# A change to a kernel

A Trainium2 kernel in raw Bass. Each change is traced through the code before it is run; then its result is given, and at the end why.

## The inputs

From the reference program:

~~~python
D_MODEL = 2048
BATCH = 1
SEQ = 256
DEPTH = 1
DEC_BATCH = 8
DEC_SEQ = 8
PAST_LEN = 256
PAGE_SIZE = 128
HEAD_DIM = 128
N_HEADS = D_MODEL // HEAD_DIM
N_ATT_HEADS = N_HEADS // 2
N_GDN_HEADS = N_HEADS - N_ATT_HEADS
W_ATT = N_ATT_HEADS * HEAD_DIM
W_GDN = N_GDN_HEADS * HEAD_DIM
D_IN = 3 * W_ATT + 4 * W_GDN + 2 * N_GDN_HEADS
MOBA_BLOCK = 256
MOBA_TOP_K = 3
Q_CHUNK = 16
GDN_CONV = 4
GDN_CHUNK = 64
D_FF = 256 * ((8 * D_MODEL // 3 + 255) // 256)
FFN_CONV = 3
NUM_BUCKETS = 32
MAX_DISTANCE = 128
EPS = 1e-6
NEG = -1e30
kernel_name = 'hymba_gdn_moba_convffn_step'
_drawn_inputs = setup_inputs
def setup_inputs(seed: int = 0) -> dict:
    key = jax.random.key(seed)
    ks = jax.random.split(key, 24)
    f32 = jnp.float32
    n_pages = PAST_LEN // PAGE_SIZE
    n_pool = (5 * DEC_BATCH * n_pages + 3) // 4
    def nrm(k, shape, s):
        return jax.random.normal(k, shape, f32) * s
    page_table = jax.random.permutation(ks[4], n_pool)[:DEC_BATCH * n_pages].reshape(DEC_BATCH, n_pages).astype(jnp.int32)
    dt = jnp.exp(jax.random.uniform(ks[12], (DEPTH, N_GDN_HEADS), f32, math.log(1e-3), math.log(1e-1)))
    return {
        'x_prompt': nrm(ks[0], (BATCH, SEQ, D_MODEL), 1.0),
        'x_sample': nrm(ks[1], (DEC_BATCH, DEC_SEQ, D_MODEL), 1.0),
        'cache_k': nrm(ks[2], (DEPTH, n_pool, PAGE_SIZE, N_ATT_HEADS, HEAD_DIM), 1.0),
        'cache_v': nrm(ks[3], (DEPTH, n_pool, PAGE_SIZE, N_ATT_HEADS, HEAD_DIM), 1.0),
        'page_table': page_table,
        'state_gdn': nrm(ks[5], (DEPTH, DEC_BATCH, N_GDN_HEADS, HEAD_DIM, HEAD_DIM), 0.1),
        'state_gdn_conv': nrm(ks[6], (DEPTH, DEC_BATCH, GDN_CONV - 1, 3 * W_GDN), 1.0),
        'state_ffn_conv': nrm(ks[7], (DEPTH, DEC_BATCH, FFN_CONV - 1, 2 * D_FF), 1.0),
        'rms_mix_w': 1.0 + nrm(ks[8], (DEPTH, D_MODEL), 0.02),
        'w_in': nrm(ks[9], (DEPTH, D_MODEL, D_IN), D_MODEL ** -0.5),
        'gdn_conv_w': nrm(ks[10], (DEPTH, GDN_CONV, 3 * W_GDN), GDN_CONV ** -0.5),
        'gdn_a_log': jnp.log(jax.random.uniform(ks[11], (DEPTH, N_GDN_HEADS), f32, 1.0, 16.0)),
        'gdn_dt_bias': dt + jnp.log(-jnp.expm1(-dt)),
        'gdn_norm_w': 1.0 + nrm(ks[13], (DEPTH, HEAD_DIM), 0.02),
        'w_out': nrm(ks[14], (DEPTH, D_MODEL, D_MODEL), D_MODEL ** -0.5),
        'rms_ffn_w': 1.0 + nrm(ks[15], (DEPTH, D_MODEL), 0.02),
        'w_up': nrm(ks[16], (DEPTH, D_MODEL, 2 * D_FF), D_MODEL ** -0.5),
        'ffn_conv_w': nrm(ks[17], (DEPTH, FFN_CONV, 2 * D_FF), FFN_CONV ** -0.5),
        'ffn_conv_b': nrm(ks[18], (DEPTH, 2 * D_FF), 0.02),
        'w_down': nrm(ks[19], (DEPTH, D_FF, D_MODEL), D_FF ** -0.5),
        'rel_bias': nrm(ks[20], (NUM_BUCKETS, N_ATT_HEADS), 0.5),
        'final_norm_w': 1.0 + nrm(ks[21], (D_MODEL,), 0.02),
    }
def setup_inputs(seed=0):
    import zlib
    import numpy as np
    out = dict(_drawn_inputs(seed))
    spreads = {}
    factors = {'gdn_norm_w': 6.364, 'rms_ffn_w': 2.745, 'ffn_conv_b': 4.121, 'final_norm_w': 2.765}
    for name, (base, spread) in spreads.items():
        noise = np.random.default_rng([zlib.crc32(name.encode()), seed]).standard_normal(out[name].shape)
        drawn = base * np.exp(spread * noise) if base else spread * noise
        out[name] = jnp.asarray(drawn.astype(out[name].dtype))
    for name, factor in factors.items():
        out[name] = (out[name] * factor).astype(out[name].dtype)
    return out
~~~

## The kernel

This version passes the check below. Parts that the changes do not touch are left out, as marked.

~~~python
import math
import numpy as np
import concourse.bass as bass
from concourse import mybir
F32 = mybir.dt.float32
F32R = mybir.dt.float32r
I32 = mybir.dt.int32
ACT = mybir.ActivationFunctionType
ALU = mybir.AluOpType
AX = mybir.AxisListType
P = 128
DM = 2048
KT = DM // P
SEQ, DB, DT = 256, 8, 8
NS = DB * DT
TOK = SEQ + NS
# ... lines 17 to 21 left out
NBK = 32
NEG = -1e30
EPS = 1e-6
SCALE = P ** -0.5
CQ = 4
CC = 256
RING = 4
BLK = 32
LEVELS = [1, 2, 4, 8, 16]
CONST_COLS = {}
def constants():
    i = np.arange(P)
    c, r = i[None, :], i[:, None]
    parts = {
        "ident": c == r,
        "ones": np.ones((P, P)),
        "upto": r <= c,
        "upto8": (r <= c) & (r // DT == c // DT),
        "same8": r // DT == c // DT,
        "negP": np.where(r <= c, 0.0, NEG),
        "neg8": np.where((r <= c) & (r // DT == c // DT), 0.0, NEG),
        "causal": np.where(c <= r, 0.0, NEG),
        "batch": (r // DT == np.arange(DB)[None, :]),
        "batch4": (r // DT % 4 == np.arange(4)[None, :]),
    }
    own = r % 32 // DT == np.arange(4)[None, :]
    parts["pick"] = np.broadcast_to(np.arange(33)[None, :] == 1, (P, 33))
# ... lines 49 to 54 stand in the diff
    parts["identB"] = cb == rb
    parts["blocks"] = c // BLK == r // BLK
    for s in LEVELS:
        parts[f"lev{s}"] = (rb // (2 * s) == cb // (2 * s)) & (rb // s != cb // s) & (rb < cb)
    m = np.arange(3 * P)
    n = np.maximum(2 * P - 1 - m, 0)
    nf = np.maximum(n, 1).astype(np.float32)
    half = NBK // 2
    large = half + (np.log(nf / np.float32(half)) / np.float32(math.log(128 / half)) * half).astype(np.int32)
    bucket = np.where(n < half, n, np.minimum(large, NBK - 1))
    parts["bucket"] = np.concatenate([bucket[None, :] == np.arange(NBK)[:, None], np.zeros((P - NBK, 3 * P))], 0)
    at = 0
    for k, v in parts.items():
        CONST_COLS[k] = (at, v.shape[1])
        at += v.shape[1]
    return np.concatenate([np.asarray(v, np.float32) for v in parts.values()], 1)
CONSTS = constants()
# ... lines 72 to 111 left out
ROOT_AT = 6
# ... lines 113 to 122 left out
def gdn_steps(g):
# ... lines 124 to 157 left out
    for j in range(2):
        s += [("P", "us", g, j)] + ([("V", "um", g, 1)] if j == 0 else [])
        for h in (2 * j, 2 * j + 1):
            s += (tail[:1] if h == 1 else []) + [("V", "us", g, h), ("G", "so", g, h)]
    if g:
        s += [("P", "gs"), ("A", "gs"), ("G", "gs")]
# ... lines 164 to 166 left out
def att_steps(g):
    s = [("G", "pk", g, 0), ("G", "pk", g, 1)]
    s = s + [("G", "hk", g)] if g else [("G", "hk", g)] + s
    s += [("V", "hk", g), ("P", "hb", g), ("V", "hb", g)]
    for t in range(3):
        s += [("P", "kv", g, t), ("A", "kv", g, t), ("G", "kv", g, t)]
    s += [("G", "pv", g, 2), ("G", "pv", g, 0), ("G", "pv", g, 1), ("G", "pv", g, 3)]
    s += [("P", "S", g, 0), ("V", "S", g, 0), ("A", "E", g, 0)]
    for h in range(4):
        if h < 3:
# ... lines 177 to 201 stand in the diff
def ffn_param_steps():
    s = []
    for r in range(5):
        s += [("P", "fp", r), ("A", "fp", r)]
    return s
# ... lines 207 to 217 stand in the diff
PACE = {"P": 0.85, "A": 1, "V": 1, "G": 1}
SPREAD = {"delta": 1.4, "attention": 1.25}
PARTS = 4
LO_LATER = 8
EARLY_A = ("hk", "hb", "pk", "pv", "kv")
def gdn_first(x, start):
    if x[1] in ("qs", "nr"):
# ... lines 225 to 231 left out
def schedule():
# ... lines 233 to 242 left out
    chain = [(x, ROOT_AT + 1) for x in scalar_steps()]
# ... lines 244 to 256 left out
    at, i = 0, 0
# ... lines 258 to 295 left out
    n, at = {}, {}
# ... lines 297 to 318 left out
def heads(ap, n):
    return ap[:, 0:4 * n].rearrange("p (h n) -> p h n", h=4)
def build(nc, I, O):
# ... lines 322 to 326 left out
        def put(self, name, shape, dt=F32):
            size = 4 * int(np.prod(shape[1:]))
            t = nc.alloc_sbuf_tensor_at(name, shape, dt, offset=self.at)
            self.at += -(-size // 64) * 64
            assert self.at <= top, (name, self.at - top)
            return t
# ... lines 333 to 340 left out
    cst = sp_.put("consts", [P, CONSTS.shape[1]])
    small = sp_.put("small", [P, 704])
# ... lines 343 to 347 left out
    reg = [m.put(f"reg{g}", [P, 12, TOK]) for g in range(2)]
    zz_at = m.at
    zz = m.put("z_gate", [P, 8, TOK])
    work_at = m.at
# ... lines 352 to 370 left out
    S = m.put("state", [P, 4, P])
# ... lines 372 to 389 left out
    ksq = nc.alloc_sbuf_tensor_at("k_squares", [P, 4, TOK], F32, offset=bv_at)
    ssm2 = nc.alloc_sbuf_tensor_at("state_s2", [P, DB, P], F32, offset=xx_at)
    upto_hi = [nc.alloc_sbuf_tensor_at(f"upto_g_hi{i}", [P, 4, P], F32R, offset=o) for i, o in ((0, dec0_at), (1, setat))]
    upto_lo = [nc.alloc_sbuf_tensor_at(f"upto_g_lo{i}", [P, 4, P], F32R, offset=o) for i, o in ((0, kb_at), (1, tk_at))]
    umask = nc.alloc_sbuf_tensor_at("u_mask", [P, 4, P], F32, offset=setat + 4 * 2048)
    w = Span(work_at)
# ... lines 396 to 400 left out
    r0.at = mixer_at + 2 * 4 * DM
# ... lines 402 to 404 left out
    abT = r0.put("ab_t", [P, TOK])
    rsb0 = r0.put("rb_rows", [P, 3 * P])
    a = Span(work_at)
    vt = a.put("v_tok", [P, 3, 4, P])
    kst_at = a.at
    pz = a.put("probs_z", [P, 2, 4 * (P + DT)])
# ... lines 411 to 428 stand in the diff
    fnewT = fm.put("ffn_new_t", [P, 2 * FT, 18])
    hf = fm.put("hid", [P, 2, 2, TOK])
    fue = fm.put("ffn_ext", [P, 2, 2, 338])
    sqb = fm.put("squares", [P, 2, 2, TOK])
    rs2 = fm.put("root", [P, TOK])
    assert fm.at <= zz_at
    frow = nc.alloc_sbuf_tensor_at("ffn_rows", [P, 20, P], F32, offset=zz_at)
    zhi = nc.alloc_sbuf_tensor_at("gated_hi", [P, 8, TOK], F32R, offset=mixer_at + 4 * 4 * TOK)
    zlo = nc.alloc_sbuf_tensor_at("gated_lo", [P, 8, TOK], F32R, offset=zz_at)
    fm = Span(work_at)
# ... lines 439 to 442 left out
    yo = nc.alloc_sbuf_tensor_at("y_rows", [P, 3, DM], F32, offset=yo_at)
# ... lines 444 to 447 left out
    psB = nc.alloc_psum_tensor("ps_small", [P, 4, 512], F32)
    b0, b1, b2, b3 = (psB[:, i, :] for i in range(4))
    def C(name, n=P, m_=None):
        at, width = CONST_COLS[name]
        return cst[0:n, at:at + (width if m_ is None else m_)]
    cols = {}
    at = 0
# ... lines 455 to 463 left out
    def diagonal(ap):
        return ap.rearrange("p (j x) -> p j x", j=4)[:, :, 0:P].rearrange("p j (h t) -> p j h t", h=4)[:, :, :, 0:DT]
# ... lines 466 to 485 left out
    done = {"P": sem("pe_step"), "V": sem("dve_step"), "A": sem("act_step"), "G": sem("pool_step")}
    link_sem = {"V": sem("dve_link"), "A": sem("act_link"), "G": sem("pool_link")}
# ... lines 488 to 492 left out
    rb_out, rb_copied, hk_in, kv_out = sem("rb_out"), sem("rb_copied"), sem("hankel_in"), [sem(f"kv_out{i}") for i in range(2)]
    pk_in = [sem(f"k_pages_in{i}") for i in range(2)]
# ... lines 495 to 500 left out
    fin = {k: sem("fin_" + k) for k in ("sq", "sqs", "ss", "ms", "mt", "mr", "r", "w", "t", "ev", "half", "x7", "y0", "y1", "out", "nt", "ne", "no")}
    links = {"V": 0, "A": 0, "G": 0}
    def link(e, E, ins):
        links[E] += 1
        ins.then_inc(link_sem[E], 1)
        e.wait_ge(link_sem[E], links[E])
    def after(e, *key):
        e.wait_ge(done[key[0]], TALLY[key])
# ... lines 509 to 519 left out
        at = 512 * (q if t < 2 else q % 2)
# ... lines 521 to 561 left out
    with block:
        @block.sync
        def _(sp):
            def load(slot, src, use):
                sp.dma_start(raw[:, slot], src).then_inc(raw_in[slot], 16)
            prompt = I["x_prompt"][0].rearrange("(t p) d -> p t d", p=P)
            sample = I["x_sample"].rearrange("b t d -> (b t) d")
            def x_quarter(q):
                cols_ = slice(512 * q, 512 * q + 512)
                sp.dma_start(xraw[:, 0:2, cols_], prompt[:, :, cols_]).then_inc(x_in[q], 16)
                if q == 0:
                    sp.dma_start(cst[:, 0:P], I["consts"][:, 0:P]).then_inc(ident_in, 16)
                sp.dma_start(xraw[0:NS, 2, cols_], sample[:, cols_]).then_inc(x_in[q], 16)
# ... lines 575 to 582 left out
            sp.dma_start(cst[:, P:], I["consts"][:, P:]).then_inc(consts_in, 16)
# ... lines 584 to 587 left out
            def up_source(i, q):
                pp_, kind, kq = q // 8, (q // 4) % 2, UP_ROWS[q % 4]
                rows = w_up[kq * CQ * P:(kq + 1) * CQ * P, :].rearrange("(k p) n -> p k n", p=P)
# ... lines 591 to 601 left out
            for it in range(NLOOP):
                for t in range(48):
                    half, q = t // 24, t % 24
# ... lines 605 to 623 left out
        def _(act):
            def finish(ins):
                ins.then_inc(done["A"], 1)
            def hi_part(c, slot, use):
                act.wait_ge(raw_in[slot], use * 16 + 16)
                if not isinstance(c, int) or c >= RING:
                    act.wait_ge(mm_done, c - RING + 1)
                act.activation(whi[:, slot], raw[:, slot], ACT.Copy).then_inc(hi_done, 1)
# ... lines 632 to 664 left out
            def step(x):
# ... lines 666 to 743 left out
                elif name == "o":
                    rows = out_rows(k[1])
                    after(act, "P", "os", *k)
                    finish(act.activation(bv[rows].rearrange("p h d -> p (h d)"), b2[rows], ACT.Copy))
                elif name == "oq":
                    rows = out_rows(k[1])
# ... lines 750 to 756 left out
                elif name == "kv":
# ... lines 758 to 764 left out
                    if 3 * g + t >= 2:
                        act.wait_ge(kv_out[t % 2 if g == 0 else (t + 1) % 2], 32 * ((3 * g + t) // 2))
                    if g == 1:
                        act.wait_ge(kv_out[t % 2], 32 * (1 if t == 1 else 2))
                    k_bank, v_bank = (b0, b1) if t == 1 else (b2, b3)
                    act.activation(kst[0:n, (3 * g + t) % 2].rearrange("p h d -> p (h d)"), k_bank[0:n], ACT.Copy)
                    finish(act.activation(vt[0:n, t].rearrange("p h d -> p (h d)"), v_bank[0:n], ACT.Copy))
                elif name == "E":
                    g, h = k
                    after(act, "V", "S", g, h)
                    s_ = sc[:, h % 2]
                    r_ = ast[:, h % 2]
                    act.activation(s_[:, 0:256], s_[:, 0:256], ACT.Exp, bias=r_[:, 0:1], accum_out=r_[:, 2:3])
                    finish(act.activation(s_[:, 256:384], s_[:, 256:384], ACT.Exp, bias=r_[:, 1:2], accum_out=r_[:, 3:4]))
                elif name == "T":
                    g, h = k
                    after(act, "P", "T", g, h)
                    finish(act.activation(pt[:, h % 2], b2[:, 0:384], ACT.Copy))
                elif name == "O":
# ... lines 784 to 792 stand in the diff
                    finish(act.activation(sc[:, q, 0:TOK], sc[:, q, 0:TOK], ACT.Exp, bias=ast[:, q, 0:1], accum_out=ast[:, q, 2:3]))
                elif name == "PT":
# ... lines 795 to 802 stand in the diff
                elif name == "OT":
# ... lines 804 to 814 stand in the diff
                    act.wait_ge(mm_done, FIRST["wg"])
                    after(act, "A", "OT", g, 1)
                    finish(act.activation(xhi[:, 4 * g:4 * g + 4, :], reg[g][:, 0:4, :], ACT.Copy))
                elif name == "fload":
                    act.wait_ge(mm_done, FIRST["wa0"])
                    act.dma_start(frow[0:88, 0:3, :], I["ffn_conv_w"][0].rearrange("m (f c) -> f m c", c=P)).then_inc(fl_in, 16)
                    act.dma_start(frow[0:88, 3, :], I["ffn_conv_b"][0].rearrange("(f c) -> f c", c=P)).then_inc(fl_in, 16)
# ... lines 822 to 824 left out
                elif name == "fp":
                    r = k[0]
                    after(act, "P", "fp", r)
                    finish(act.activation(pF[:, :, 4 * r:4 * r + 4].rearrange("p f j -> p j f"),
                                          psB[:, r % 2, 0:4 * 88].rearrange("p (j f) -> p j f", j=4), ACT.Copy))
# ... lines 830 to 887 left out
            def f_hi(wv, par, pair):
                act.wait_ge(f["h"], wv + 1)
                act.activation(hhi[:, par, 2 * pair:2 * pair + 2, :], hf[:, pair], ACT.Copy).then_inc(f["hhi"], 1)
# ... lines 891 to 902 left out
            for it in range(NLOOP):
                for t in range(48):
                    half, q = t // 24, t % 24
# ... lines 906 to 911 left out
            def new_rows_out(r):
                m_ = min(4, 18 - 4 * r)
                act.wait_ge(fin["nt"], r + 1)
                act.activation(frow[0:88, 4 * r:4 * r + m_, :],
                               psA[0:88, r % 4, 0:m_ * P].rearrange("p (j c) -> p j c", j=m_), ACT.Copy).then_inc(fin["ne"], 1)
# ... lines 917 to 925 left out
            def rows_of_y(q):
                for t in range(3):
                    rows = y_rows(t, q)
                    act.wait_ge(fin["t"], 3 * q + t + 1)
                    act.activation(yo[rows, t, y_cols(t, q)], psA[rows, t, :], ACT.Copy).then_inc(fin["ev"], 1)
# ... lines 931 to 954 left out
            act.activation(yo[:, 1, 0:1024], yo[:, 1, 0:1024], ACT.Copy, scale=root_).then_inc(fin["y1"], 1)
            act.activation(yo[:, 1, 1024:1536], yo[:, 1, 1024:1536], ACT.Copy, scale=root_)
            act.wait_ge(fin["t"], 11)
            act.activation(yo[:, 1, 1536:2048], psA[:, 1, :], ACT.Copy, scale=root_).then_inc(fin["y1"], 1)
        @block.vector
        def _(dve):
            def finish(ins):
                ins.then_inc(done["V"], 1)
            def chain(ins):
                link(dve, "V", ins)
            def tt(out, a_, b_, op):
                return dve.tensor_tensor(out, a_, b_, op)
            def lo_part(c, slot):
                dve.wait_ge(hi_done, c + 1)
                dve.tensor_tensor(wlo[:, slot], raw[:, slot], whi[:, slot].bitcast(F32), ALU.subtract).then_inc(lo_done, 1)
            def evac(n):
                name, p = PAIRS[n]
                bank = 2 * (n % 2)
# ... lines 973 to 980 left out
                if name[0] == "a":
# ... lines 982 to 985 left out
                    tt(reg[g][:, kind * 4 + h:kind * 4 + h + 2, :], two, over_heads(root1, 2), ALU.mult).then_inc(evac_done, 1)
# ... lines 987 to 1012 left out
            def add_pair(m_):
# ... lines 1014 to 1016 left out
                bank = 2 * (n % 2)
                k0 = 2 * out_pair(name, p)
                x = xres[:, k0:k0 + 2, :]
                tt(x, psA[:, bank:bank + 2, 0:TOK], x, ALU.add).then_inc(add_done, 1)
# ... lines 1021 to 1029 left out
            def step(x):
# ... lines 1031 to 1078 left out
                    dve.tensor_copy(sm("ab", P, 0, 32), b1[:, 0:32])
                    chain(dve.tensor_copy(sm("ab", NS, 32, 48), b1[0:NS, 32:48]))
# ... lines 1081 to 1225 left out
                elif name == "oc":
                    g, u = k
                    rows = out_rows(u)
# ... lines 1229 to 1246 left out
                elif name == "o1":
                    u = k[1]
                    rows = out_rows(u)
# ... lines 1250 to 1253 left out
                elif name == "o2":
                    u = k[1]
                    rows = out_rows(u)
# ... lines 1257 to 1273 left out
                elif name == "us":
# ... lines 1275 to 1281 left out
                    bank = h % 2 * 2
# ... lines 1283 to 1287 left out
                elif name == "hb":
# ... lines 1289 to 1297 left out
                    finish(tt(win, win, over_free(C("ownneg"), DT), ALU.add))
                elif name == "S":
                    g, h = k
                    after(dve, "P", "S", g, h)
                    s_ = sc[:, h % 2]
                    b_ = psB[:, h % 2, :]
                    if h == 0:
                        after(dve, "V", "hk", g)
                    dve.scalar_tensor_tensor(out=s_[:, 0:256], in0=b_[:, 0:256], scalar=SCALE, in1=bm[:, h, :],
                                             op0=ALU.mult, op1=ALU.add)
                    chain(dve.scalar_tensor_tensor(out=s_[:, 256:384], in0=b_[:, 256:384], scalar=SCALE,
                                                   in1=bm[:, h, P:2 * P], op0=ALU.mult, op1=ALU.add))
                    dve.tensor_reduce(ast[:, h % 2, 0:1], s_[:, 0:256], AX.X, ALU.max, negate=True)
                    finish(dve.tensor_reduce(ast[:, h % 2, 1:2], s_[:, 256:384], AX.X, ALU.max, negate=True))
                elif name == "N":
                    g, h = k
                    s_ = sc[:, h % 2]
                    after(dve, "A", "E", g, h)
                    r_ = ast[:, h % 2]
                    chain(dve.reciprocal(r_[:, 4:6], r_[:, 2:4]))
# ... lines 1318 to 1339 stand in the diff
                elif name == "SN":
                    q = k[1]
                    after(dve, "A", "SE", *k)
                    chain(dve.reciprocal(ast[:, q, 4:5], ast[:, q, 2:3]))
                    finish(dve.tensor_scalar(sc[:, q, 0:TOK], sc[:, q, 0:TOK], ast[:, q, 4:5], None, ALU.mult))
                elif name == "mg":
                    g = k[0]
                    after(dve, "A", "mg", g)
                    four = slice(4 * g, 4 * g + 4)
                    finish(tt(zlo[:, four, :], zz[:, four, :], zhi[:, four, :].bitcast(F32), ALU.subtract))
                elif name == "ma":
                    g = k[0]
                    after(dve, "A", "ma", g)
                    four = slice(4 * g, 4 * g + 4)
                    finish(tt(xlo[:, four, :], reg[g][:, 0:4, :], xhi[:, four, :].bitcast(F32), ALU.subtract))
# ... lines 1355 to 1387 left out
            def second_mean():
                dve.wait_ge(ssq2, 1)
                dve.tensor_scalar(rs2[:, :], b3[:, 0:TOK], 1.0 / DM, EPS, ALU.mult, ALU.add).then_inc(rms_v, 1)
# ... lines 1391 to 1444 left out
            def f_add(blk, d):
                dve.wait_ge(mm_done, down_start(blk) + d + 1)
                x = xres[:, 2 * d:2 * d + 2, :]
                bank = 2 * (d % 2)
                tt(x, psB[:, bank:bank + 2, 0:TOK], x, ALU.add).then_inc(f["add"], 1)
# ... lines 1450 to 1462 left out
            dve.memset(small[0:1, 0:1], 0.0).then_inc(f["add"], 2)
# ... lines 1464 to 1472 left out
            for it in range(NLOOP):
                for t in range(48):
                    half, q = t // 24, t % 24
# ... lines 1476 to 1505 left out
            for j in range(2):
                if j:
                    dve.wait_ge(mm_done, down_start(NB - 1) + 8)
                else:
                    dve.wait_ge(fin["half"], 1)
                tt(xres[:, 14 + j, :], psB[:, 2 + j, 0:TOK], xres[:, 14 + j, :], ALU.add).then_inc(fin["x7"], 1)
# ... lines 1512 to 1526 left out
            scale(every, 0, slice(0, 1024)).then_inc(fin["y0"], 1)
            scale(every, 0, slice(1024, 1536))
            dve.wait_ge(fin["t"], 10)
            scale(every, 0, slice(1536, 2048), psA[:, 0, :]).then_inc(fin["y0"], 1)
            scale(low, 2, slice(0, 1024)).then_inc(fin["y0"], 1)
            scale(high, 2, slice(0, 512))
            dve.wait_ge(fin["t"], 12)
            scale(high, 2, slice(512, 1024), psA[high, 2, :]).then_inc(fin["y0"], 1)
        @block.tensor
        def _(pe):
            def finish(ins):
                ins.then_inc(done["P"], 1)
# ... lines 1539 to 1555 left out
            def project(c):
# ... lines 1557 to 1573 left out
                bank = 2 * (n % 2)
# ... lines 1575 to 1582 left out
            def turn(out, in_, n):
                return pe.transpose(out, in_, C("ident", n, n))
# ... lines 1585 to 1591 left out
            def step(x):
# ... lines 1593 to 1623 left out
                elif name == "ab":
                    after(pe, "V", "wab")
                    after(pe, "V", "root")
                    for kk_ in range(KT):
                        at = 32 * (kk_ % 4)
                        ins = pe.matmul(b0[at:at + 32, 0:TOK], wabs[:, kk_, :], xres[:, kk_, :], start=kk_ < 4, stop=kk_ >= KT - 4,
                                        skip_group_check=True)
# ... lines 1631 to 1800 left out
                elif name == "ot":
                    n = unit(k[1])[0]
                    rows = out_rows(k[1])
# ... lines 1804 to 1836 left out
                elif name == "gs":
                    pe.wait_ge(new_done, 12)
                    after(pe, "V", "us", 1, 2)
                    rows = gnew[:, :, :].rearrange("p r f -> p (r f)")
# ... lines 1841 to 1863 left out
                elif name == "T":
                    g, h = k
                    after(pe, "V", "N", g, h)
                    if h == 0:
                        after(pe, "A", "kv", g, 2)
                    s_ = sc[:, h % 2]
                    turn(b2[:, 0:P], s_[:, 256:384], P)
                    turn(b2[:, P:2 * P], s_[:, 0:P], P)
                    finish(turn(b2[:, 2 * P:3 * P], s_[:, P:2 * P], P))
                elif name == "O":
                    g, h = k
                    after(pe, "A", "T", g, h)
                    if h:
                        after(pe, "A", "O", g, h - 1)
                    pe.matmul(b3[:, 0:SEQ], vt[:, 0, h, :], pt[:, h % 2, 0:SEQ], start=True, stop=False)
                    finish(pe.matmul(b3[:, P:SEQ], vt[:, 1, h, :], pt[:, h % 2, SEQ:SEQ + P], start=False, stop=True))
                elif name == "hb":
                    g = k[0]
                    after(pe, "V", "hk", g)
                    after(pe, *(("A", "OT", 0, 1) if g else ("V", "oz", 1, 2)))
                    if g == 0:
                        after(pe, "A", "gs")
# ... lines 1886 to 1926 stand in the diff
                    for j in range(4):
                        pe.wait_ge(pv_in[j], 32 * (2 * g + q + 1))
                        for i in range(2):
                            for h in range(4):
                                at = P * j + 32 * h
                                pe.matmul(b3[32 * h:32 * h + 32, 384:512], pz[:, i, at:at + 32], vp[:, j, i, h, :],
                                          start=j == 0 and i == 0, stop=False, skip_group_check=True)
                    for h in range(4):
                        ins = pe.matmul(b3[32 * h:32 * h + 32, 384:512], po[0:NS, 32 * h:32 * h + 32], vt[0:NS, 2, h, :],
                                        start=False, stop=True, skip_group_check=True)
# ... lines 1937 to 1943 stand in the diff
                    if r >= 2:
                        after(pe, "A", "fp", r - 2)
                    for j in range(4):
                        ins = turn(psB[:, r % 2, 88 * j:88 * j + 88], frow[0:88, 4 * r + j, :], 88)
                    finish(ins)
                else:
# ... lines 1950 to 1955 left out
            def up(c, blk, q):
# ... lines 1957 to 1964 left out
                bank = 2 * (pair % 2)
                products(c, q % RING, psA[:, bank:bank + 2, :], UP_ROWS[turn_] * CQ, turn_ == 0, turn_ == 3, xhi, xlo)
            def down(c, blk, d, par, first_tile=None):
# ... lines 1968 to 1971 left out
                bank = 2 * (d % 2)
# ... lines 1973 to 1979 left out
            for it in range(NLOOP):
                for t in range(48):
                    half, q = t // 24, t % 24
# ... lines 1983 to 2038 left out
        def _(pool):
            def finish(ins):
                ins.then_inc(done["G"], 1)
# ... lines 2042 to 2069 left out
            def step(x):
# ... lines 2071 to 2125 left out
                elif name == "so":
                    g, h = k
                    if h == 4:
                        after(pool, "V", "st", g, 1)
                        pool.dma_start(O["sp"][0, 0, 4 * g:4 * g + 4].rearrange("h d e -> d h e"), S[:, :, :]).then_inc(st_out, 16)
                    else:
                        after(pool, "V", "us", g, h)
                        head = STATE_HEADS[h]
                        pool.dma_start(O["ss"][0, :, 4 * g + head].rearrange("b d e -> d b e"), state(head)).then_inc(s_out[head], 16)
                elif name == "gs":
                    after(pool, "A", "gs")
                    rows_p = 72
                    gp_ = O["gcp"][0, 0].rearrange("r (f c) -> (r f) c", c=P)
                    gs_ = O["gcs"][0].rearrange("b r (f c) -> (b r f) c", c=P)
# ... lines 2140 to 2144 left out
                elif name == "rbcopy":
                    pool.wait_ge(rb_out, 16)
                    pool.dma_start(rb_copies, rb_dram.unsqueeze(1).broadcast_to([NH, P, 3 * P])).then_inc(rb_copied, 16)
                elif name == "hk":
                    g = k[0]
                    if g == 0:
                        pool.wait_ge(rb_copied, 16)
# ... lines 2152 to 2158 stand in the diff
                    g, t = k
                    n, c0 = unit(t)
                    after(pool, "A", "kv", g, t)
                    hs = slice(4 * g, 4 * g + 4)
                    for key, tile_ in (("k", kst[0:n, (3 * g + t) % 2]), ("v", vt[0:n, t])):
                        if t < 2:
                            out = O[key + "p"][0, 0, c0:c0 + n, hs]
                        else:
                            out = O[key + "s"][0, :, :, hs].rearrange("b t h d -> (b t) h d")
                        pool.dma_start(out, tile_).then_inc(kv_out[(3 * g + t) % 2], 16)
                elif name in ("pk", "pv"):
                    g, b = k
                    if (g, name, b) == (0, "pk", 0):
                        pool.wait_ge(pt_in, 16)
                    page = [pool.value_load(ptab[0:1, 2 * b + i:2 * b + i + 1], min_val=0, max_val=n_pool - 1) for i in range(2)]
# ... lines 2174 to 2180 stand in the diff
                        if b > 3 or g:
                            after(pool, "P", "PV", *((g, 0) if b > 3 else (0, 1)))
                        cache, tile_, arrived = I["cache_v"], vp, pv_in
                    if (g, name, b) == (0, "pk", 0):
                        after(pool, "V", "um", 1, 1)
                        pool.wait_ge(st_out, 32)
                    elif (g, name, b) == (0, "pv", 2):
                        pool.wait_ge(gs_out, 16 * 7)
                    elif (g, name, b) == (0, "pv", 0):
                        after(pool, "V", "us", 1, 3)
                        for i in range(4):
# ... lines 2192 to 2197 stand in the diff
                    g = k[0]
# ... lines 2199 to 2205 stand in the diff
                    for i in range(2):
                        pool.wait_ge(kv_out[i], 32 * 3)
                    finish(pool.memset(fue[:, :, :, 0:2], 0.0))
                else:
                    raise KeyError(x)
            def square_sum(p, squared, summed):
                pool.wait_ge(squared, p + 1)
# ... lines 2213 to 2216 left out
                    link(pool, "G", pool.tensor_tensor(two[:, 0, :], two[:, 0, :], two[:, 1, :], ALU.add))
# ... lines 2218 to 2266 left out
            for it in range(NLOOP):
                for t in range(48):
                    half, q = t // 24, t % 24
# ... lines 2270 to 2272 left out
            pool.dma_start(O["fcp"][0, 0].rearrange("r (f c) -> f r c", c=P), frow[0:88, 0:2, :]).then_inc(fin["no"], 16)
# ... lines 2274 to 2283 left out
            for i in range(2):
                        pool.wait_ge(kv_out[i], 32 * 3)
# ... lines 2286 to 2288 left out
_OUTS = [("yp", (1, SEQ, DM)), ("ys", (DB, DT, DM)), ("kp", (1, 1, SEQ, NH, P)), ("vp", (1, 1, SEQ, NH, P)),
# ... lines 2290 to 2292 left out
def kernel(**inputs):
# ... lines 2294 to 2298 left out
    I = {n[3:-5]: nc.dram_tensor(n, a.shape, mybir.dt.from_np(a.dtype), kind="ExternalInput").ap() for n, a in arrays.items()}
    O = {n: nc.dram_tensor(f"out_{n}_dram", s, F32, kind="ExternalOutput").ap() for n, s in _OUTS}
# ... lines 2301 to 2303 left out
~~~

## The check

Each version is built for the chip and then run in the instruction-level simulator with its race detector on. The run must end, and the outputs must be finite and agree with the reference within bounds. A version can fail by a data race, a semaphore race, a deadlock, NaN or inf, wrong values, a read of memory that it has not written, or a refusal by the build. The simulator fills memory that was never written with NaN and refuses most reads of bytes that still belong to an earlier tile. The race detector takes semaphore waits and drains, with what follows from them, as order. Queue order serves between TensorE's matmuls and transposes, except in the row-tile case below; on another engine it does not order a compute instruction's write after an earlier compute instruction's read, whatever the distance. It also counts as data races, when nothing orders them, two engines on one PSUM bank and 32-partition quadrant, reads included; two matmuls from different row tiles of one tiling mode into one bank and quadrant; and two Pool instructions in which different Q7 cores both read or both write the same 16 partitions, the cores being counted from each operand's start partition. A wait on an engine's compute instruction covers its earlier compute instructions. Most reads of SBUF or PSUM bytes last written under another tensor's name are refused, padding included.

## Change 1, to the kernel above

~~~diff
--- before.py
+++ after.py
@@ -49,6 +49,7 @@
     parts["norms8"] = r == 32 * (np.arange(8)[None, :] % 4) + np.arange(8)[None, :] // 4
     parts["rep8"] = r == np.arange(32)[None, :] % DT
     parts["own"] = own
+    parts["ownscale"] = np.where(own, SCALE, 0.0)
     parts["ownneg"] = np.where(own, 0.0, NEG)
     cb, rb = np.arange(BLK)[None, :], r % BLK
     parts["four16"] = np.arange(16)[None, :] == r % 32
@@ -177,25 +178,17 @@
             s += [("P", "S", g, h + 1), ("V", "S", g, h + 1)]
         s += [("V", "N", g, h), ("P", "T", g, h), ("A", "T", g, h)] + ([("A", "E", g, h + 1)] if h < 3 else [])
         s += [("P", "O", g, h), ("A", "O", g, h)]
-    s += [("P", "kt", g, 0), ("G", "qz", g), ("A", "kt", g, 0), ("V", "kt", g, 0), ("V", "qz", g, 0)]
-    soft = []
-    for q in range(2):
-        for b in range(4 * q, 4 * q + 4):
-            s += [("P", "SS", g, b)]
-            if b < DB - 2:
-                s += [("G", "pk", g, b + 2)]
-            s += soft[:1]
-            if b < DB - 1:
-                s += [("P", "kt", g, b + 1)] + soft[1:3] + [("A", "kt", g, b + 1), ("V", "kt", g, b + 1)]
-            soft = soft[3:]
-            if b == 3:
-                s += [("V", "SS", g, 0), ("V", "qz", g, 1), ("A", "SE", g, 0), ("V", "SN", g, 0)]
-                soft = [("P", "PT", g, 0), ("A", "PT", g, 0), None,
-                        ("P", "PV", g, 0), ("A", "PV", g, 0), None,
-                        ("P", "OT", g, 0), ("A", "OT", g, 0), None]
-            s = [x for x in s if x]
-            if ("P", "PV", g, 0) in s and ("G", "pv", g, 4) not in s:
-                s += [("G", "pv", g, 4 + j) for j in range(4)]
+    s += [("G", "qz", g), ("A", "qr", g, 0, 0), ("A", "qr", g, 0, 1)]
+    soft = {2: [("P", "PT", g, 0), ("A", "PT", g, 0)],
+            3: [("P", "PV", g, 0), ("A", "PV", g, 0), ("P", "OT", g, 0), ("A", "OT", g, 0)] + [("G", "pv", g, 4 + j) for j in range(4)]}
+    for p in range(DB // 2):
+        for b in (2 * p, 2 * p + 1):
+            s += [("V", "kt", g, b)] + ([("G", "pk", g, b + 2)] if b < DB - 2 else [])
+        if p == 2:
+            s += [("V", "SN", g, 0)]
+        s += [("P", "SS", g, p)] + soft.get(p, [])
+        if p == 1:
+            s += [("V", "SS", g, 0), ("A", "qr", g, 1, 0), ("A", "SE", g, 0), ("A", "qr", g, 1, 1)]
     s += [("V", "SS", g, 1), ("A", "SE", g, 1), ("V", "SN", g, 1), ("P", "PT", g, 1), ("A", "PT", g, 1), ("P", "PV", g, 1),
           ("A", "PV", g, 1), ("P", "OT", g, 1), ("A", "OT", g, 1)]
     return s
@@ -207,11 +200,11 @@
 LENGTH = {
     "P": {"nr": 14, "np": 6, "cg": 5, "kk": 12, "tk": 6, "tv": 6, "pl": 11, "dx": 13, "ph": 6, "dh": 9, "pf": 8, "df": 9, "u": 9,
           "os": 12, "ot": 6, "gs": 7,
-          "ks": 9, "us": 12, "sh": 11, "kv": 12, "S": 11, "O": 12, "kt": 10, "hb": 6, "SS": 6, "PT": 4, "PV": 16, "OT": 2, "ab": 30},
-    "A": {"sc2": 25, "sc5": 24, "ab": 10, "qs": 15, "nc": 8, "pl": 8, "o": 10, "oq": 3, "kv": 16, "E": 14, "SE": 9, "gs": 10, "kt": 8, "PT": 9, "fp": 22},
+          "ks": 9, "us": 12, "sh": 11, "kv": 12, "S": 11, "O": 12, "hb": 6, "SS": 13, "PT": 4, "PV": 16, "OT": 2, "ab": 30},
+    "A": {"sc2": 25, "sc5": 24, "ab": 10, "qs": 15, "nc": 8, "pl": 8, "o": 10, "oq": 3, "kv": 16, "E": 14, "SE": 9, "gs": 10, "qr": 16, "PT": 9, "fp": 22},
     "V": {"sc1": 11, "sc3": 50, "sc4": 15, "ss": 0, "gt": 5, "dm": 15, "dc": 1, "kk": 20, "kq": 9, "tk": 0, "bv": 0,
           "o2": 13, "oz": 1, "dx": 15, "dh": 4, "df": 17, "dg": 6, "ks": 8, "st": 0, "oc": 18, "o1": 0, "um": 0, "us": 33, "hk": 8,
-          "S": 16, "N": 9, "SS": 15, "SN": 7, "kt": 8, "hb": 12, "qz": 3},
+          "S": 16, "N": 9, "SS": 26, "SN": 7, "kt": 14, "hb": 12},
     "G": {"rn": 5, "or": 3, "so": 0, "si": 0, "gs": 0, "zm": 8, "zv": 0, "kv": 0, "pk": 0, "pv": 0, "hk": 110, "mk": 14, "xd": 0, "qz": 0},
 }
 AHEAD = {"P": 0, "A": -1, "V": -1, "G": -4}
@@ -411,18 +404,19 @@
     kst = nc.alloc_sbuf_tensor_at("k_tok", [P, 2, 4, P], F32, offset=kst_at)
     po = a.put("probs_own", [P, P])
     ktp_at = a.at
-    ktp = a.put("k_t_past", [P, 4, 2 * P])
+    a.put("k_t_past", [P, 4, 2 * P])
     bm = nc.alloc_sbuf_tensor_at("bias_q", [P, 4, 2 * P], F32, offset=ktp_at)
     bs = a.put("bias_s", [P, 2 * P + 96])
     sc = a.put("scores", [P, 2, 384])
     pt_at = a.at
     pt = a.put("probs_t", [P, 2, 384])
-    qz = nc.alloc_sbuf_tensor_at("q_z", [P, 4 * (P + DT)], F32, offset=pt_at)
     kp = a.put("k_pages", [P, 2, 2, 4, P])
     vp_at = a.at
     vp = a.put("v_pages", [P, 4, 2, 4, P])
     ob = a.put("o_tok", [P, P])
-    ast = a.put("att_small", [P, 2, 8])
+    ast = small[:, 640:656].rearrange("p (a b) -> p a b", a=2)
+    qr = [nc.alloc_sbuf_tensor_at("q_rep0", [P, 4, 4, BLK], F32, offset=pt_at), a.put("q_rep1", [P, 4, 4, BLK])]
+    kT = nc.alloc_sbuf_tensor_at("k_t_blocks", [P, 2, (ktp_at - work_at) // 4], F32, offset=work_at)
     gst = nc.alloc_sbuf_tensor_at("gdn_new_rows", [P, 6, P], F32, offset=ue_at)
     fm = Span(mixer_at)
     pF = fm.put("ffn_params_t", [P, 2 * FT, 20])
@@ -784,9 +778,15 @@
                     g, h = k
                     after(act, "P", "O", g, h)
                     finish(act.activation(reg[g][:, h, 0:SEQ], b3[:, 0:SEQ], ACT.Copy))
-                elif name == "kt":
-                    after(act, "P", "kt", *k)
-                    finish(act.activation(ktp[:, :, 0:P], heads(b0, P), ACT.Copy))
+                elif name == "qr":
+                    g, q, half = k
+                    after(act, "A", "O", g, 3)
+                    if g:
+                        after(act, "P", "SS", 0, 3)
+                    for i in (2 * half, 2 * half + 1):
+                        for d in range(4):
+                            ins = act.activation(qr[q][32 * i:32 * i + 32, d], reg[g][32 * d:32 * d + 32, 0:4, SEQ + 32 * q:SEQ + 32 * q + 32], ACT.Copy)
+                    finish(ins)
                 elif name == "SE":
                     q = k[1]
                     after(act, "V", "SS", *k)
@@ -795,8 +795,8 @@
                     after(act, "P", "PT", *k)
                     after(act, "G", "qz", k[0])
                     for i in range(2):
-                        act.activation(diagonal(pz[:, i, :]), b3[:, i * P:i * P + P].rearrange("p (h j t) -> p j h t", h=4, j=4), ACT.Copy)
-                    finish(act.activation(po[0:NS, :], b3[0:NS, 256:384], ACT.Copy))
+                        act.activation(diagonal(pz[:, i, :]), b0[:, 256 + i * P:384 + i * P].rearrange("p (h j t) -> p j h t", h=4, j=4), ACT.Copy)
+                    finish(act.activation(po[0:NS, :], b1[0:NS, 256:384], ACT.Copy))
                 elif name == "PV":
                     after(act, "P", "PV", *k)
                     finish(act.activation(ob[:, :], b3[:, 384:512], ACT.Copy))
@@ -804,11 +804,11 @@
                     g, q = k
                     after(act, "P", "OT", *k)
                     finish(act.activation(reg[g][:, 0:4, SEQ + 32 * q:SEQ + 32 * q + 32],
-                                          b3[:, 0:P].rearrange("p (h s) -> p h s", h=4), ACT.Copy))
+                                          b3[:, 256:384].rearrange("p (h s) -> p h s", h=4), ACT.Copy))
                 elif name == "mg":
                     g = k[0]
                     after(act, "V", "oz", g, 2)
-                    after(act, "P", "SS", 0, DB - 1)
+                    after(act, "P", "SS", 0, 3)
                     finish(act.activation(zhi[:, 4 * g:4 * g + 4, :], zz[:, 4 * g:4 * g + 4, :], ACT.Copy))
                 elif name == "ma":
                     g = k[0]
@@ -1318,22 +1318,26 @@
                     dve.tensor_scalar(s_[:, 0:256], s_[:, 0:256], r_[:, 4:5], None, ALU.mult)
                     finish(dve.tensor_scalar(s_[:, 256:384], s_[:, 256:384], r_[:, 5:6], None, ALU.mult))
                 elif name == "kt":
-                    after(dve, "P", "kt", *k)
-                    finish(dve.tensor_copy(ktp[:, :, P:2 * P], heads(b1, P)))
-                elif name == "qz":
-                    g, q = k
-                    after(dve, "G", "qz", g)
-                    if q:
-                        after(dve, "P", "SS", g, 3)
-                    finish(dve.tensor_copy(diagonal(qz), reg[g][:, 0:4, SEQ + 32 * q:SEQ + 32 * q + 32]
-                                           .rearrange("p h (j t) -> p j h t", j=4)))
+                    g, b = k
+                    dve.wait_ge(pk_in[b % 2], 64 * (DB // 2 * g + b // 2 + 1))
+                    if b == 0:
+                        after(dve, "A", "O", g, 3)
+                        for i in range(2):
+                            dve.wait_ge(kv_out[i], 32 * ((2, 1), (3, 3))[g][i])
+                    elif b > 1:
+                        after(dve, "P", "SS", g, b // 2 - 1)
+                    finish(dve.transpose(kT[:, b % 2, 0:1024], kp[:, b % 2].rearrange("p i h d -> p (i h d)")))
                 elif name == "SS":
                     g, q = k
-                    after(dve, "P", "SS", g, 4 * q + 3)
+                    after(dve, "P", "SS", g, 2 * q + 1)
                     after(dve, "V", "hb", g)
                     o_ = 2 * P + 32 - 32 * q
-                    dve.scalar_tensor_tensor(out=sc[:, q, 0:256], in0=b2[:, 0:256], scalar=SCALE, in1=bs[:, 0:256],
-                                             op0=ALU.mult, op1=ALU.add)
+                    past, total = (ap.rearrange("p (a x) -> p a x", a=4) for ap in (sc[:, q, 0:256], bs[:, 0:256]))
+                    for j in range(4):
+                        at = CONST_COLS["ownscale"][0] + j
+                        chain(dve.scalar_tensor_tensor(out=past, in0=psB[:, 0:4, 64 * j:64 * j + 64],
+                                                       scalar=cst[:, at:at + 1], in1=total, op0=ALU.mult, op1=ALU.add))
+                        total = past
                     chain(dve.scalar_tensor_tensor(out=sc[:, q, 256:TOK], in0=b2[:, 256:TOK], scalar=SCALE,
                                                    in1=bs[:, o_:o_ + NS], op0=ALU.mult, op1=ALU.add))
                     finish(dve.tensor_reduce(ast[:, q, 0:1], sc[:, q, 0:TOK], AX.X, ALU.max, negate=True))
@@ -1886,41 +1890,32 @@
                     for h in range(4):
                         ins = pe.matmul(b2[32 * h:32 * h + 32, 0:P + DT], C("rep8"), bm[:, h, 0:P + DT], start=True, stop=True)
                     finish(ins)
-                elif name == "kt":
-                    g, b = k
-                    pe.wait_ge(pk_in[b % 2], 32 * (DB // 2 * g + b // 2 + 1))
-                    if b == 0:
-                        after(pe, "A", "O", g, 3)
-                    else:
-                        after(pe, "A", "kt", g, b - 1)
-                        after(pe, "V", "kt", g, b - 1)
-                    for i, bank in ((0, b0), (1, b1)):
-                        for h in range(4):
-                            ins = turn(bank[:, h * P:(h + 1) * P], kp[:, b % 2, i, h, :], P)
-                    finish(ins)
                 elif name == "SS":
-                    g, b = k
-                    q, j = b // 4, b % 4
-                    after(pe, "A", "kt", g, b)
-                    after(pe, "V", "kt", g, b)
-                    if j == 0:
-                        after(pe, "V", "qz", g, q)
+                    g, p = k
+                    q, half = p // 2, p % 2
+                    after(pe, "V", "kt", g, 2 * p + 1)
+                    if half == 0:
+                        after(pe, "A", "qr", g, q, 1)
                         if q:
                             after(pe, "V", "SS", g, 0)
                         for h in range(4):
                             pe.matmul(b2[32 * h:32 * h + 32, 256:TOK], reg[g][:, h, SEQ + 32 * q:SEQ + 32 * q + 32],
                                       reg[g][:, 4 + h, SEQ:TOK], start=True, stop=True)
-                    for h in range(4):
-                        ins = pe.matmul(b2[32 * h:32 * h + 32, 0:256], qz[:, P * j + 32 * h:P * j + 32 * h + 32], ktp[:, h, :],
-                                        start=j == 0, stop=j == 3, skip_group_check=True)
+                    keys = kT[:, :, 0:1024].rearrange("p s (i h d) -> p s i h d", i=2, h=4)
+                    for d in range(4):
+                        for h in range(4):
+                            for i in range(4):
+                                rows = slice(32 * i, 32 * i + 32)
+                                ins = pe.matmul(psB[32 * h:32 * h + 32, i, P * half:P * half + P], qr[q][rows, d, h, :],
+                                                keys[rows, :, :, h, 32 * d:32 * d + 32], start=d == 0, stop=d == 3)
                     finish(ins)
                 elif name == "PT":
                     q = k[1]
                     after(pe, "V", "SN", *k)
                     after(pe, *(("A", "OT", k[0], 0) if q else ("A", "O", k[0], 3)))
-                    turn(b3[:, 0:P], sc[:, q, 0:P], P)
-                    turn(b3[:, P:2 * P], sc[:, q, P:2 * P], P)
-                    finish(turn(b3[0:NS, 2 * P:3 * P], sc[:, q, 2 * P:TOK], P))
+                    turn(b0[:, 256:384], sc[:, q, 0:P], P)
+                    turn(b0[:, 384:512], sc[:, q, P:2 * P], P)
+                    finish(turn(b1[0:NS, 256:384], sc[:, q, 2 * P:TOK], P))
                 elif name == "PV":
                     g, q = k
                     after(pe, "A", "PT", g, q)
@@ -1937,7 +1932,7 @@
                     finish(ins)
                 elif name == "OT":
                     after(pe, "A", "PV", *k)
-                    finish(turn(b3[:, 0:P], ob[:, :], P))
+                    finish(turn(b3[:, 256:384], ob[:, :], P))
                 elif name == "fp":
                     r = k[0]
                     pe.wait_ge(fl_in, 16 * (2 + DB))
@@ -2152,7 +2147,7 @@
                         pool.wait_ge(s_out[2], 32)
                         after(pool, "P", "us", 1, 1)
                     else:
-                        after(pool, "P", "SS", 0, DB - 1)
+                        after(pool, "P", "SS", 0, 3)
                     src = bass.AP(rb_copies.tensor, 4 * g * P * 3 * P + P - 1, [[3 * P - 1, P], [P * 3 * P, 4], [1, 2 * P]])
                     pool.dma_start(bm[:, :, :], src).then_inc(hk_in, 16)
                 elif name == "kv":
@@ -2174,7 +2169,7 @@
                     if name == "pk":
                         slot = b % 2
                         if b > 1 or g:
-                            after(pool, "P", "kt", *((g, b - 2) if b > 1 else (0, DB - 2 + b)))
+                            after(pool, "V", "kt", *((g, b - 2) if b > 1 else (0, DB - 2 + b)))
                         cache, tile_, arrived = I["cache_k"], kp, pk_in
                     else:
                         slot = b % 4
@@ -2192,6 +2187,11 @@
                             pool.wait_ge(s_out[i], 32)
                     for i in range(2):
                         src = cache[0].rearrange("n s h d -> n s (h d)")[bass.DynSlice(page[i], 1), :, 512 * g:512 * g + 512]
+                        if name == "pk":
+                            for s_ in range(2):
+                                half = src.rearrange("a (b s y) c -> (a b) s y c", b=2, s=2)[:, s_]
+                                pool.dma_start(kp[64 * i:64 * i + 64, slot, s_].rearrange("p h d -> p (h d)"), half).then_inc(arrived[slot], 16)
+                            continue
                         pool.dma_start(tile_[:, slot, i].rearrange("p h d -> p (h d)"), src.rearrange("a s c -> (a s) c"))\
                             .then_inc(arrived[slot], 16)
                 elif name == "qz":
@@ -2199,7 +2199,6 @@
                     after(pool, "A", "O", g, 3)
                     for i in range(2):
                         pool.wait_ge(kv_out[i], 32 * ((2, 1), (3, 3))[g][i])
-                    pool.memset(qz[:, :], 0.0)
                     finish(pool.memset(pz[:, :, :], 0.0))
                 elif name == "fz":
                     after(pool, "V", "ma", 1)
~~~

### Trace

1. Hunks in order.
- Constants: `ownscale`, 4 columns, `SCALE` or 0.
- `att_steps`: `kt` becomes a V step, `A qr` is new, `P SS` runs per pair p = 0..3.
- `LENGTH`: weights only.
- Allocation: `ktp`, `qz` gone; `ast` in `small[:, 640:656]`; `qr[0]` at `pt_at`, `qr[1]` new; `kT` at `work_at`.
- ACT `qr`: copies from `reg[g]` into `qr[q]`.
- ACT `PT`: reads b0, b1. `OT`: reads `b3[:, 256:384]`. `mg`: waits on `P SS 0 3`.
- DVE `kt`: `dve.transpose` of `kp` into `kT`, `pk_in` 64 per use. DVE `SS`: reads `psB[:, 0:4, ...]`.
- PE `SS`: 32-row matmuls into banks 0..3. `PT` into b0, b1. `OT` into b3.
- Pool: `hk` and `pk` waits renamed, `pk` in four DMAs, `qz` memset dropped.

2. `pk_in`. Each `pk` issues 2×2 DMAs of +16, so 64. `kt` waits `64 * (4g + b//2 + 1)`: 64 for g0 b0, 256 for g0 b7, 320 for g1 b0. The refill `pk b+2` waits on `V kt b`, which follows the earlier threshold, so only one batch can meet each wait. Counts agree.

3. Space and names. `ast` (64 bytes) leaves the span, `q_rep1` adds 4·4·32·4 = 2048 bytes, constants add 16. The total cannot be formed from the printed lines. `qr[0]` is 2048 bytes inside the 3072 of `pt`. The `cols` table of `small` is left out; 656 is within 704. Each `ast` column is written by `S`, `E`, `N` before its read.

4. What does `kT` overlay? `vt` is 3·4·128·4 = 6144 bytes, `pz` 2·544·4 = 4352, `po` 512; `ktp_at - work_at` = 11008. So `kT` is `[P, 2, 2752]` fp32, 22016 bytes, slot stride 11008.
- Slot 0, `0:1024`: bytes 0..4096, `vt[:, 0:2]`.
- Slot 1: bytes 11008..15104, exactly `bm`.
`vt[:, 2]` (4096..6144), `pz` and `po` are untouched, and `PV` reads only `vt[0:NS, 2]`.

5. Are the old readers of those bytes ordered before `kt`? `kt 0` waits on `A O g 3`, which waited on `P O g 3`, the last matmul reading `vt[:, 0:2]`. It also waits on `kv_out`: for g0, 64 and 32 (t0, t2 on semaphore 0, t1 on 1); for g1, 96 and 96. The V-row DMAs are covered. `kt 1` has no wait of its own, but queues behind `kt 0`'s waits. `bm` readers: `V S g 3` reaches `A O g 3` through `E`, `N`, `T`; `P hb` is an earlier PE instruction than `P O g 3`. Both are ordered by waits. For `b > 1`, `after P SS g, b//2-1` covers the reader of both slots. In g1, `G hk` rewrites `bm` after `P SS 0 3`; ACT `kv` rewrites `vt` after `P kv`, a later PE step (the wait stands in left-out lines).

6. `qr` writes. `qr[0]` overlays `pt`, last read by `P O g 3`, covered by `after A O g 3`. `qr[1]` in g1 waits on `P SS 0 3`. In g1 ACT `T` rewrites `pt` after `P T 1 0`, later than every g0 `SS`. `qr g 1` reads `reg` columns 288..320; `OT g 0` writes 256..288. The copies move 32 partitions from start 32d to start 32i, both quadrant starts; the Trainium skill does not say whether ScalarE refuses such a shift. All 4×4 blocks are written before `after A qr g q 1`.

7. Values. `kp[64i+32b+y, slot, s]` holds page i, token 64b+32s+y. The Trainium skill, "VectorE: DVE Perf Modes", states that the DVE transpose turns 32×32 blocks in place. So quadrant r of `kT` holds 32 dims on partitions and keys 64r+32s+y along the row. A matmul gives N = 2·2·32 = 128 columns: 64·slot + 32s + y, at `P*half`, so batch j sits at columns 64j of bank r. DVE `SS` sums four j with `ownscale`, into `past` column 64r+x, the key index. Layout is consistent.

8. Accumulation flags. For bank i, quadrant h, `start=d == 0` opens one group; d = 1..3 add. Half 1 clears bits of the bank but leaves half 0's finished data, and the own scores in `b2[:, 256:320]`. No wrong sum here.

9. Row tiles among the tiled matmuls. Row tile i writes only bank i, so the 64 matmuls of one step never share a bank across row tiles. The own-score matmuls use K = 128, a 128×32 tiling, against 32×32 tiles: a different mode, which the check's rule does not name, though it is a risk on b2.

10. Banks against other engines, p = 0, 1. `SS 0` waits on `qr`, which waited on `A O g 3`; that covers ACT reads of b2, b3, and DVE reads of b0, b1 through `E`. `V SS g 0` waits on `P SS g 1`.

11. p = 2 and 3. The step order is: `V SN 0`, `P SS 2`, `P PT 0`, `A PT 0`, `V kt 6`, `V kt 7`, `P SS 3`, `P PV 0`. `P SS 2` waits on `V SS g 0`, closing the DVE reads. `A PT 0` waits on `P PT 0` and then reads `b0[:, 256:512]` and `b1[0:NS, 256:384]`. `P SS 3` writes `psB[32h:32h+32, i, 128:256]` for i = 0..3, so b0 and b1, all quadrants. Does anything order it after `A PT 0`? Its printed waits: `after(pe, "V", "kt", g, 7)` only, since `half == 1` skips the rest. `V kt 7` waits on `pk_in[1]` and `P SS g 2`. `pk 7` waited on `V kt 5`. None of these leads to ACT `PT`. `after A PT` appears first in `P PV`, after `SS 3`. The step list orders issue, not completion across engines. The Trainium skill, "PSUM — Partial Sum Buffer", states that two engines on one bank and quadrant collide even at disjoint columns, and the check counts it as a data race. ACT's read of b0, b1 and PE's write in `SS 3` are unordered.

12. Remaining places. `V SS g 1` waits only on `P SS g 3` and reads all four banks, while `P PV 0` and `P OT 0` write b3 at 384:512 and 256:384, and ACT `PV`, `OT` read b3. No wait joins them: a second conflict, on b3. `P PT 1` waits on `V SN g 1` and `A OT g 0`, which closes b0 and b1 there. The step order is one linear list in which each printed wait names an earlier step, so no cycle appears. The removed `V qz` took its wait on `G qz`; ACT `PT` keeps its own for `pz`.

13. Weighing. Semaphore counts, overlays and values hold up. A build refusal (the partition-shifted copy, the four-dimensional moving operand, space) would come first but rests on unknown builder behaviour. The missing order in step 11 is structural on the printed lines and is met in g0, ahead of the b3 conflict in step 12. The forecast is a data race on PSUM banks b0 and b1 between ACT `PT` and PE `SS 3`.

Verdict before the run: it fails with a data race (chance of passing: 7 in 100).

### Result

The version failed with a data race.

~~~text
PsumBankConflict: PSUM bank conflict (core 0): PE WRITE(ps_small) and the earlier Activation READ(ps_small) both use PSUM bank 4, partitions 0-31, and nothing orders them: the earlier instruction is Activation instruction #324 and engine PE is only synchronized with Activation instructions through #321.
Prior Instruction I-2078 : ACT Activation out=[dt.float32@probs_z_108_set+544:[[1088, 128], [136, 4], [32, 4], [1, 8]]] in=[dt.float32@ps_small_set+384:[[2048, 128], [8, 4], [32, 4], [1, 8]], 0, 1, 0] func=ActivationFunctionType.Copy 
Current Instruction I-10663 :  PE Matmult wait:S[dve_step]>=150 out=[dt.float32@ps_small_set+128:[[2048, 32], [1, 128]]] in=[dt.float32@k_t_blocks_121_set:[[5504, 32], [2752, 2], [512, 2], [1, 32]], dt.float32@q_rep1_120_set:[[512, 32], [1, 32]]] start_tensor_calc=True stop_tensor_calc=False tile_size=(32, 32) tile_position=(0, 0) 
~~~

## Trying a fix

Step 11 found it: bank 4 is b0; Activation #324 is `PT` reading offset 384, PE writes offset 128 from `q_rep1`, synchronized through #321. `SS` 3 needs a wait on `A PT g 0`. For step 12's b3 slip, `V SS g 1` needs one on `A OT g 0`.

~~~diff
--- before.py
+++ after.py
@@ -1331,4 +1331,6 @@
                     g, q = k
                     after(dve, "P", "SS", g, 2 * q + 1)
+                    if q:
+                        after(dve, "A", "OT", g, 0)
                     after(dve, "V", "hb", g)
                     o_ = 2 * P + 32 - 32 * q
@@ -1895,4 +1897,6 @@
                     q, half = p // 2, p % 2
                     after(pe, "V", "kt", g, 2 * p + 1)
+                    if p == 3:
+                        after(pe, "A", "PT", g, 0)
                     if half == 0:
                         after(pe, "A", "qr", g, q, 1)
~~~

`SS` 3 now follows both ACT `PT` reads. `V SS g 1` follows `A OT g 0`, which follows `P OT`, `A PV` and `P PV`, so b3 is quiet. Both waits name steps earlier in the list, and none of those depends on the waiting step. The merged order of the chains is left out, so a cycle is a small risk; a hidden race or wrong value in the later group is the larger one. A pass is likely. Chance of passing: 80 in 100.

The patched version passed the check.

The run confirms that the two waits together pass the check; the patched version was not run on a chip. The patch cures the fault. It gives up the overlap of `SS` 3 with ACT `PT`, and of `V SS g 1` with `PV` and `OT` of q = 0. The b3 wait rests on printed lines, but no run tested it alone and no message showed that conflict. No other place to mend shows in the printed lines.

## Why change 1 failed

The deciding rule is the one that step 11 names: two engines on one bank and quadrant collide whatever the columns, reads included. In the kernel before the change `PT` used b3, `SS` wrote only b2 and `V SS` read only b2, so neither `SS` step shared a bank with `PT`. The change put `PT` into b0 and b1 and spread `SS` over b0 to b3, and no wait ordered `SS` 3 after ACT `PT`. On a chip an overlap in time raises the collision error and can corrupt the read (not run).

The trace in hindsight. Step 11 decided it. The result settles step 13's doubts: the build accepted the partition-shifted copy, the four-dimensional moving operand and the space. The patched version keeps step 9's mixed tilings on b2, so the checker does not object; the chip stays open. Step 12's b3 conflict follows from the printed lines and is closed by a wait of its own, but no run showed it. Steps 3 (`cols`) and 5 (the `kv` wait) rested on left-out lines. Two slips decided nothing: step 5 says that `kt 1` has no wait of its own, but it waits on `pk_in[1]`; step 12 says that `V SS g 1` waits only on `P SS g 3`, but it also waits on `V hb g`. Neither wait orders the accesses in conflict.

To carry over. When a change spreads a matmul step over more PSUM banks or moves a staging area into another bank, list every other engine's accesses to each bank and quadrant, reads included, and find for each pair an order, in either direction, that waits or drains give, disjoint columns included.
